# A change to a kernel

A Trainium2 kernel in Tile. Each change is traced through the code before it is run; then its result is given, and at the end why.

## The inputs

From the reference program:

~~~python
D_MODEL = 1024
BATCH = 1
SEQ = 512
DEPTH = 2
GRID_W = 64
CTX_LEN = 256
N_EVEN = (DEPTH + 1) // 2
N_ODD = DEPTH // 2
HEAD_DIM_A = 64
E_A = D_MODEL
HEADS_A = E_A // HEAD_DIM_A
E_B = D_MODEL
LORA_W = 64
LORA_A = 64
SHORT_CONV = 3
E_C = 2 * D_MODEL
CONF_CONV = 31
PROJ_EVEN = 4 * E_A + 4 * E_B
EVEN_SPLITS = [E_A, 2 * E_A, 3 * E_A, 4 * E_A, 4 * E_A + E_B, 4 * E_A + 2 * E_B, 4 * E_A + 3 * E_B]
RMS_EPS = 1e-6
LN_EPS = 1e-5
GN_EPS = 64e-5
kernel_name = "hybrid_rwkv7_shortconv_conformer_dit"
_drawn_inputs = setup_inputs
def setup_inputs(seed: int = 0) -> dict:
    key = jax.random.key(seed)
    ks = iter(jax.random.split(key, 40))
    nrm = lambda shape, s: jax.random.normal(next(ks), shape, jnp.float32) * s
    uni = lambda shape, lo, hi: jax.random.uniform(next(ks), shape, jnp.float32, lo, hi)
    D = D_MODEL
    return {
        "x": nrm((BATCH, SEQ, D), 1.0),
        "c": nrm((BATCH, D), 1.0),
        "ctx": nrm((BATCH, CTX_LEN, D), 1.0),
        "c_ctx": nrm((D,), 1.0),
        "mod_w": nrm((DEPTH, D, 3 * D), 0.5 * D ** -0.5),
        "mod_b": nrm((DEPTH, 3 * D), 0.01),
        "g_pre": 1.0 + nrm((DEPTH, D), 0.02),
        "g_post": 1.0 + nrm((DEPTH, D), 0.02),
        "ev_w_in": nrm((N_EVEN, D, PROJ_EVEN), D ** -0.5),
        "ev_w_out": nrm((N_EVEN, E_A + E_B, D), (E_A + E_B) ** -0.5),
        "ev_mu_rkv": uni((N_EVEN, 3, E_A), 0.0, 1.0),
        "ev_mu_wa": uni((N_EVEN, 2, D), 0.0, 1.0),
        "ev_w0": uni((N_EVEN, 2, E_A), -6.0, -0.5),
        "ev_w1": nrm((N_EVEN, 2, D, LORA_W), D ** -0.5),
        "ev_w2": nrm((N_EVEN, 2, LORA_W, E_A), 0.5 * LORA_W ** -0.5),
        "ev_a0": nrm((N_EVEN, 2, E_A), 0.1),
        "ev_a1": nrm((N_EVEN, 2, D, LORA_A), D ** -0.5),
        "ev_a2": nrm((N_EVEN, 2, LORA_A, E_A), 0.5 * LORA_A ** -0.5),
        "ev_k_k": 0.85 + nrm((N_EVEN, E_A), 0.05),
        "ev_k_a": 1.0 + nrm((N_EVEN, E_A), 0.05),
        "ev_r_k": nrm((N_EVEN, 2, HEADS_A, HEAD_DIM_A), 0.1),
        "ev_lnx_w": 1.0 + nrm((N_EVEN, E_A), 0.02),
        "ev_lnx_b": nrm((N_EVEN, E_A), 0.01),
        "ev_sc_w": nrm((N_EVEN, SHORT_CONV, E_B), SHORT_CONV ** -0.5),
        "od_w_in": nrm((N_ODD, D, 3 * E_C), D ** -0.5),
        "od_dw_w": nrm((N_ODD, CONF_CONV, E_C), CONF_CONV ** -0.5),
        "od_dw_b": nrm((N_ODD, E_C), 0.01),
        "od_ln_w": 1.0 + nrm((N_ODD, E_C), 0.02),
        "od_ln_b": nrm((N_ODD, E_C), 0.01),
        "od_w_out": nrm((N_ODD, E_C, D), E_C ** -0.5),
    }
def setup_inputs(seed=0):
    import zlib
    import numpy as np
    out = dict(_drawn_inputs(seed))
    spreads = {}
    factors = {'mod_b': 3.266,
     'g_pre': 3.867,
     'g_post': 6.965,
     'ev_mu_wa': 3.896,
     'ev_w1': 6.425,
     'ev_w2': 6.448,
     'ev_a0': 7.632,
     'ev_k_k': 22.088,
     'ev_k_a': 2.817,
     'ev_lnx_w': 200.0,
     'ev_lnx_b': 200.0,
     'od_dw_b': 8.0,
     'od_ln_w': 133.541,
     'od_ln_b': 200.0,
     'ctx': 3.237,
     'c_ctx': 7.036}
    for name, (base, spread) in spreads.items():
        noise = np.random.default_rng([zlib.crc32(name.encode()), seed]).standard_normal(out[name].shape)
        drawn = base * np.exp(spread * noise) if base else spread * noise
        out[name] = __import__('jax').numpy.asarray(drawn.astype(out[name].dtype))
    for name, factor in factors.items():
        out[name] = (out[name] * factor).astype(out[name].dtype)
    return out
~~~

## The kernel

This version passes the check below. Parts that the changes do not touch are left out, as marked.

~~~python
import math
from contextlib import ExitStack, nullcontext
import concourse.bass as bass
import concourse.tile as tile
from concourse import mybir
from concourse._compat import with_exitstack
F32 = mybir.dt.float32
F32R = mybir.dt.float32r
AF = mybir.ActivationFunctionType
ALU = mybir.AluOpType
PSUM = bass.MemoryType.PSUM
DRAM = bass.MemoryType.DRAM
P = 128
D = 1024
KT = 8
SEQ = 512
CTX = 256
TOK = CTX + SEQ
NPAIR = 8
CH = 64
NCTX = CTX // CH
NLAT = SEQ // CH
NCH = NCTX + NLAT
EC = 2048
NDFT = 79
NPROD = 119
POOL_SPLIT = ("bg", "zb")
# ... lines 28 to 35 stand in the diff
FILL_Z = (0, 1, 1, 1, 3, 3, 3, 3)
ZR = (slice(0, 64), slice(64, 128))
KAPPA = math.exp(-0.5)
# ... lines 39 to 47 left out
def kernel_body(ctx: ExitStack, tc: tile.TileContext, I: dict, out: bass.AP):
    nc = tc.nc
    V, S, G, T = nc.vector, nc.scalar, nc.gpsimd, nc.tensor
    def mm(o, lhsT, rhs, start, stop):
        return T.matmul(o, lhsT, rhs, start=start, stop=stop)
    def mm3(o, ah, al, bh, bl, start, stop):
        T.matmul(o, ah, bh, start=start, stop=False)
        T.matmul(o, ah, bl, start=False, stop=False)
        T.matmul(o, al, bh, start=False, stop=stop)
    cp = ctx.enter_context(tc.tile_pool(name="cp", bufs=1))
    dp = ctx.enter_context(tc.tile_pool(name="dp", bufs=1, space=DRAM))
    def const(name, shape, dt=F32):
        return cp.tile(shape, dt, tag=name, name=name)
    ident = const("ident", [P, P])
# ... lines 62 to 76 left out
    for gi, grp in enumerate(COLS):
        colt.append(const(f"cols{gi}", [P, sum(n for _, n in grp)]))
        off = 0
        for nm, n in grp:
            colpos[nm] = (gi, off, n)
            off += n
    def col(nm, j, n=1):
        gi, off, _ = colpos[nm]
        return colt[gi][:, off + j : off + j + n]
# ... lines 86 to 89 left out
    modc1 = const("modc1", [P, 24])
    gsc1 = const("gsc1", [P, 8])
    hcol = const("hcol", [P, 80])
# ... lines 93 to 99 stand in the diff
    wo = I["ev_w_out"][0]
    ORDER = list(range(8, 16)) + list(range(8))
    env = {"lo": V}
    def bank(name, tag):
        return ps.tile([P, 512], F32, tag=tag, name=name, bufs=2 if tag in ("at", "zo") else 1)
    def hilo(src, raw, hi, lo, eng=nc.sync):
        if eng:
            eng.dma_start(raw if len(src.shape) == 2 else raw.rearrange("p (k c) -> p k c", c=src.shape[2]), src)
# ... lines 108 to 112 left out
    def outproj(m0, tags, ks, held, early=lambda k: (None, None, None)):
        acc = [[bank(f"o{m0 + m}{n}", tags[2 * m + n]) for n in range(2)] for m in range(2)]
        for k in ks:
            y, yr, ws = early(k)
# ... lines 117 to 121 left out
            else:
                if yr is None:
                    yr = op.tile([P, 256], F32, tag="yr", name=f"yr{m0}_{k}", bufs=4)
# ... lines 125 to 137 left out
    l0, rs = ExitStack(), ExitStack()
# ... lines 139 to 141 left out
    def ps_mm(name):
        flip["mm"] ^= 1
        return ps.tile([P, 512], F32, tag=f"mm{flip['mm']}", name=name)
    def ps_at(name):
        return ps.tile([P, 512], F32, tag="at", name=name, bufs=2)
    cvp = l0.enter_context(tc.tile_pool(name="cvp", bufs=1, reuse_waits="tile"))
# ... lines 148 to 157 stand in the diff
        return t.rearrange("p (c x) -> p c x", x=x)
    def small(name, shape):
        return cvp.tile(shape, F32, tag=name, name=name)
    ones = small("ones", [P, 1])
    G.memset(ones, 1.0)
# ... lines 163 to 169 stand in the diff
    Nt = small("Nt", [P, 16, 32])
    ss6 = small("ss6", [P, 16])
    lorl = [[cvp.tile([P, SEQ], F32R, tag=f"{t}{z}", name=f"{t}{z}") for z in range(2)] for t in ("tanhl", "xal")]
    hlat = tuple(hlp.tile([P, KT, SEQ], F32R, tag=t, name=t) for t in ("hlh", "hll"))
    E0 = w("E", "hctx", F32R).rearrange("p (a k c) -> p a k c", a=2, k=KT)
    hch, hcl = E0[:, 0], E0[:, 1]
    E1 = w("E", "ectx")
    G.memset(sg[:, :, 0:66:65], 0.0)
    uhs = [ps.tile([P, 512], F32, tag=f"uh{i}", name=f"uh{i}") for i in range(2)]
    half = {}
    def hc(nmh, j):
        return hcol[:, half[nmh] + j : half[nmh] + j + 1]
    def start():
        for gi, (grp, tag) in enumerate(zip(COLS, ("P", "kk", "kd", "a"))):
            rw = w(tag, f"rows{gi}")
            n_all = 0
            for nm, n in grp:
                src = colsrc[nm]
                while len(src.shape) > 1:
                    src = src.rearrange("a b -> (a b)" if len(src.shape) == 2 else "a b c -> (a b c)")
# ... lines 190 to 202 left out
        mws = [E1[:, D * q : D * q + D] for q in range(4)] + [w("X", "mw4"), w("O", "mw5")]
        mp = ps.tile([P, 512], F32, tag="zo", name="mp", bufs=2)
        V.memset(mp, 0.0)
        for kt in range(KT):
            for b in range(2):
                mw = mws[(2 * kt + b) % 6]
                nc.sync.dma_start(mw, I["mod_w"][0, kt * P : (kt + 1) * P, b * D : b * D + D])
# ... lines 210 to 216 stand in the diff
            S.activation(rs, ss6[:, j : j + 1], AF.Sqrt, bias=epsr[:, 0:1], scale=1.0 / D)
            V.reciprocal(rs, rs)
            V.tensor_scalar(out=tokt[j], in0=tokt[j], scalar1=rs, scalar2=None, op0=ALU.mult)
        for kt in range(KT):
            for c0, cn in ((0, 1), (257, 2), (771, 1)):
                G.memset(hp[kt][:, c0 : c0 + cn], 0.0)
# ... lines 223 to 228 left out
        mrow = E1[:, 0:512]
# ... lines 230 to 234 left out
        V.tensor_tensor(out=modc0.rearrange("p (q j) b -> p q j b", q=4),
                        in0=mt.rearrange("p (j q x) -> p q j x", j=4, q=4)[:, :, :, 0:2],
                        in1=col("mod_b0", 0, 16).rearrange("p (q j) -> p q j", q=4).unsqueeze(3).to_broadcast([P, 4, 4, 2]),
                        op=ALU.add)
        V.scalar_tensor_tensor(out=gsc0, in0=modc0[:, 8:16, :], scalar=1.0,
                               in1=col("g_pre0", 0, 8).unsqueeze(2).to_broadcast([P, 8, 2]),
                               op0=ALU.add, op1=ALU.mult)
# ... lines 242 to 252 left out
        V.tensor_scalar(out=omu, in0=col("mu_rkv", 0, 24), scalar1=-1.0, scalar2=1.0, op0=ALU.mult, op1=ALU.add)
        V.tensor_scalar(out=hmu, in0=col("mu_rkv", 0, 24), scalar1=0.5, scalar2=None, op0=ALU.mult)
        V.tensor_scalar(out=hka, in0=col("k_a", 0, 8), scalar1=0.5, scalar2=None, op0=ALU.mult)
        V.tensor_scalar(out=oka, in0=hka, scalar1=-1.0, scalar2=1.0, op0=ALU.mult, op1=ALU.add)
# ... lines 257 to 262 left out
    def start_w1():
        w1 = []
        for x, tags in (("w", ("tmp", "tmp")), ("a", ("tmp", "r_"))):
            w1.append([w(t, f"{x}1{b}").rearrange("p (k z r) -> p k z r", k=4, z=2) for b, t in enumerate(tags)])
            for b in range(2):
                for z in range(2):
                    nc.sync.dma_start(w1[-1][b][:, :, z, :],
                                        I[f"ev_{x}1"][0, z, 512 * b : 512 * b + 512].rearrange("(k p) r -> p k r", p=P))
        nc.sync.dma_start(blk, I["blk"])
# ... lines 272 to 280 stand in the diff
        pwc = ps_at("pwc")
        for kt in range(KT):
            h1 = hp[kt][:, 1:771]
            dh = w("AR", f"dh{kt}")[:, 0:770]
            G.tensor_tensor(out=dh, in0=hp[kt][:, 0:770], in1=hp[kt][:, 2:772], op=ALU.add)
            V.scalar_tensor_tensor(out=dh, in0=dh, scalar=0.5, in1=h1, op0=ALU.mult, op1=ALU.subtract)
            for (zi, pl) in ((0, pwl), (1, pal)):
                xw = E1[:, (2 * kt + zi) % 4 * D : (2 * kt + zi) % 4 * D + 770]
# ... lines 289 to 297 left out
        for i, pl in enumerate((pwl, pal)):
# ... lines 299 to 301 left out
            for z in range(2):
                rows, hr, lr = (slice(64 * x, 64 * x + 64) for x in (z, i, 1 - i))
# ... lines 304 to 311 left out
    def load_w(cb, name):
        lo_for(name)
        src = w_in[:, cb * P : (cb + 1) * P].rearrange("(k p) c -> p k c", p=P)
# ... lines 315 to 322 left out
        S.activation(res, pl, AF.Copy, scale=omu[:, j : j + 1])
        V.scalar_tensor_tensor(out=res[:, 1:n], in0=pl[:, 0 : n - 1], scalar=hmu[:, j : j + 1],
                               in1=res[:, 1:n], op0=ALU.mult, op1=ALU.add)
        V.scalar_tensor_tensor(out=res[:, 0 : n - 1], in0=pl[:, 1:n], scalar=hmu[:, j : j + 1],
                               in1=res[:, 0 : n - 1], op0=ALU.mult, op1=ALU.add)
    def project(p, which, rc=None):
        nm = "rkv"[which] + str(p)
        wt = first_w.pop() if nm == "k0" else load_w(which * 8 + p, nm)
        if rc is not None:
            pc = ps_mm("pc" + nm)[:, :CTX]
# ... lines 333 to 346 left out
    def prep_ctx(b, between=None):
        st = state(False, b)
        for which in (1, 2):
            st["rkv"[which]] = t = w("rkv"[which] + "_", "rkv"[which] + st["nm"])
            for p, cs in st["parts"]:
                project(p, which, t[:, cs])
                if between:
                    between()
# ... lines 355 to 366 stand in the diff
        if st is not None and i is not None:
            for x in st["anc"][min(i, len(st["anc"]) - 1)]:
                es.enter_context(tc.issue_after(x))
        return es
    def rsqrt(y, hx, u):
        V.tensor_scalar(out=y.bitcast(I32), in0=hx.bitcast(I32), scalar1=-0.5, scalar2=RMAGIC, op0=ALU.mult, op1=ALU.add)
        for _ in range(3):
# ... lines 374 to 376 left out
    def light(st, an=None):
# ... lines 378 to 383 left out
    def light0(st):
        lat, nm, parts = st["lat"], st["nm"], st["parts"]
        k_, r_ = st["k"], st.get("r")
        if lat:
# ... lines 388 to 395 left out
            for i in range(2):
                rows = slice(64 * i, 64 * i + 64)
# ... lines 398 to 405 left out
        def low_(i, z, name):
            pl = ps_at(name)
            if lat:
                rows = slice(64 * i, 64 * i + 64)
# ... lines 410 to 416 left out
        sq = w("tmp", "sq" + nm)
        for p, cs in parts:
# ... lines 419 to 425 left out
        V.tensor_scalar(out=hx, in0=ct.rearrange("p (a b) -> p a b", b=32)[:, :, 0], scalar1=1e-24, scalar2=0.5,
                        op0=ALU.max, op1=ALU.mult)
# ... lines 428 to 431 left out
        for p, cs in parts:
# ... lines 433 to 438 left out
    bufs = {}
    def buf(tag, st, z=0):
        key = (tag, st["lat"], st["p"] % 2, z)
        if key not in bufs:
            if tag == "E" and not st["lat"]:
                t = E1[:, st["p"] % 2 * 2 * D : st["p"] % 2 * 2 * D + 2 * D]
            else:
                t = w(tag, "%s%d%d%d" % key)
            bufs[key] = t.rearrange("p (h q x) -> p h q x", h=2, q=16) if tag == "E" else ch3(t, P)
        return bufs[key]
    def lightz(st, z):
        lat, nm, parts, low, kk = (st[x] for x in ("lat", "nm", "parts", "low", "kk"))
        k_, r_, bon = st["k"], st.get("r"), st.get("bon")
        pl = low(0, z, f"lw{nm}{z}")
        for p, cs in parts:
# ... lines 454 to 458 left out
        for p, cs in parts:
# ... lines 460 to 466 left out
        S.activation(cumf, cumf, AF.Exp, scale=-0.5 * KAPPA)
        PC = w(f"PC{z}", f"PC{nm}{z}")
# ... lines 469 to 471 left out
        for p, cs in parts:
            V.tensor_scalar(out=kd[:, cs], in0=a[:, cs], scalar1=hka[:, p : p + 1], scalar2=oka[:, p : p + 1],
                            op0=ALU.mult, op1=ALU.add)
        V.tensor_tensor(out=kd, in0=kd, in1=k_, op=ALU.mult)
        if lat:
            p = st["p"]
            bt = w("tmp", "bt" + nm) if z else bon
            G.tensor_scalar(out=bt, in0=kd, scalar1=col("r_k", 8 * z + p), scalar2=None, op0=ALU.mult)
            if z:
                G.tensor_tensor(out=bon, in0=bon, in1=bt, op=ALU.add)
# ... lines 482 to 556 stand in the diff
                pb = ps_at("pbon" + nm)
                mm(pb, blk, bon, True, True)
                V.scalar_tensor_tensor(out=bon, in0=pb, scalar=0.5, in1=v_, op0=ALU.mult, op1=ALU.mult)
        st["po"] = po
        for x in HEAVY[lat]:
            {"A": pa, "B": pb, "N": nt, "V": pv, "O": po}[x]()
    def solve(st):
        nm, E = st["nm"], st["E"]
        Xt = w("X", "X" + nm)
# ... lines 566 to 572 stand in the diff
        for i in range(31, 0, -1):
            c0 = i // 2
            m = 16 - c0
            tv = tmp[:, : i * m].rearrange("p (a b) -> p a b", b=m)
            V.tensor_tensor(out=tv, in0=X[:, :i, i : i + 1].to_broadcast([P, i, m]),
                            in1=Y[:, i : i + 1, c0:].to_broadcast([P, i, m]), op=ALU.mult)
            V.tensor_tensor(out=Y[:, :i, c0:], in0=Y[:, :i, c0:], in1=tv, op=ALU.add)
        R1 = Nt
        R2 = Yt.rearrange("p (a b) -> p a b", b=32)
        V.transpose(R1.rearrange("p q (c r) -> p c r q", r=2), Y.rearrange("p (a b) c -> p c a b", a=2))
        V.transpose(R2, R1)
        Gs = Xt[:, 0:512].rearrange("p (a b) -> p a b", b=32)
# ... lines 585 to 597 stand in the diff
        for q in range(16):
# ... lines 599 to 711 stand in the diff
        proj(wt, pz, hlat)
        g = cvp.tile([P, SEQ], F32, tag="gz", name=f"g{nm}{p}")
        S.activation(g, pz, AF.Tanh, scale=0.5)
        V.scalar_tensor_tensor(out=g, in0=g, scalar=1.0, in1=pz, op0=ALU.add, op1=ALU.mult)
# ... lines 716 to 740 stand in the diff
        project(p, 0)
        gz = gate(p, 24, "za")
        nc.sync.dma_start(psp[p, 3], gz)
    def after(anchor):
        return tc.issue_after(anchor) if anchor is not None else nullcontext()
    def conv_branch(p, an=None):
        anchors = [None if an is None or x is None else an[x] for x in ((0, 2, 4, 6) if p == 7 else CONV_AFTER)]
# ... lines 748 to 757 left out
        V.tensor_tensor(out=cx[:, :, 1:65], in0=ch3(pxb), in1=ch3(cg), op=ALU.mult)
# ... lines 759 to 767 left out
        V.tensor_tensor(out=yb, in0=pbg, in1=yb, op=ALU.mult)
        with after(anchors[3]):
            gz = gate(p, 56, "zb")
        G.tensor_tensor(out=yb, in0=yb, in1=gz, op=ALU.mult)
        nc.sync.dma_start(ysp[8 + p], yb)
    hp = start()
# ... lines 774 to 780 left out
    def rest(n=1):
        for g in range(mv["n"], min(mv["n"] + n, 16)):
            half_, kt = g // 8, g % 8
# ... lines 784 to 786 left out
            for q in range(4):
                u = 4 * half_ + q
                layer, c0 = (0, 2 * D + 512 * u) if u < 2 else (1, 512 * (u - 2))
                nc.gpsimd.dma_start(mws[q], I["mod_w"][layer, kt * P : (kt + 1) * P, c0 : c0 + 512])
            for q in range(4):
                mm(mv["acc"][32 * q : 32 * q + 2, :], s2[:, kt, :], mws[q], kt == 0, kt == KT - 1)
            if kt == KT - 1:
# ... lines 794 to 800 stand in the diff
            for j in range(2):
                T.transpose(mt[:, (2 * b + j) * P : (2 * b + j + 1) * P], row[:, j * P : (j + 1) * P], ident)
        src = mt.rearrange("p (j q x) -> p q j x", j=4, q=4)[:, :, :, 0]
        for dst, u0, n, bias in (((gate0, 0, 2, col("mod_b0", 16, 8)), (modc1[:, 0:8], 2, 2, col("mod_b1", 0, 8)))
                                 if half_ == 0 else ((modc1[:, 8:24], 0, 4, col("mod_b1", 8, 16)),)):
            V.tensor_tensor(out=dst.rearrange("p (q j) -> p q j", q=n), in0=src[:, u0 : u0 + n],
                            in1=bias.rearrange("p (q j) -> p q j", q=n), op=ALU.add)
        if half_ == 0:
# ... lines 809 to 828 left out
    for s in range(12):
        st = sts[s]
# ... lines 831 to 839 left out
        for x in STAGE[s >= 4]:
# ... lines 841 to 855 left out
            elif x == "C":
                conv_branch(s - 3, st["anchor"])
                if s == 10:
                    rs.close()
                    op = rs.enter_context(tc.tile_pool(name="op", bufs=1, reuse_waits="tile", side="right"))
# ... lines 861 to 878 left out
    def early(k):
# ... lines 880 to 883 left out
        y = yr = None
        if i < 4:
            y = w(("kk", "kd", "a", "P")[i], f"ye{k}", F32R)[:, 0:512]
            yr = w(("lw", "k_", "r_", "lw")[i], f"yre{k}")[:, 0:256]
        if tag == "E":
            if not eE:
                e = w("E", "wE", F32R)
                eE.extend([e[:, (2 * j + x) * D : (2 * j + x + 1) * D] for x in range(2)] for j in range(2))
# ... lines 892 to 898 stand in the diff
        lp = l1.enter_context(tc.tile_pool(name="lp", bufs=1, reuse_waits="tile"))
        BUFS = {"wz": 4, "wa": 10, "wb": 10, "pt": 2, "xr": 8, "a": 4, "pr": 2, "raw": 3}
        def lt(tag, name, dt=F32):
            return (lq if tag in ("xr", "pr") else lp).tile([P, 512 if tag in ("a", "pr") else D], dt, tag=tag, name=name,
                                                            bufs=BUFS[tag])
        def split(src, name, tag):
# ... lines 905 to 962 left out
        lq = rs.enter_context(tc.tile_pool(name="lq", bufs=1, reuse_waits="tile", side="right"))
# ... lines 964 to 973 left out
        V.tensor_tensor(out=dfl, in0=dfw, in1=dfh, op=ALU.subtract)
# ... lines 975 to 1072 left out
        for n in range(2):
# ... lines 1074 to 1076 left out
            def go(j, m):
                yh, yl = ys[j]
                ms = slice(m * P, (m + 1) * P)
                wh, wl = (t[:, (j % 2) * 512 : (j % 2) * 512 + 512] for t in wf[j // 2])
                mm3(acc[m], yh[:, ms], yl[:, ms], wh, wl, j == 0, j == 15)
            for j in range(16):
                if j % 2 == 0:
                    src = w2[j * P : (j + 2) * P, sl].rearrange("(a p) c -> p a c", p=P)
# ... lines 1085 to 1107 left out
    rs.close()
def _consts():
    import numpy as np
    f = np.float32
    ident = np.eye(P, dtype=f)
    blk = np.zeros((P, P), f)
    blk[:64, :64] = 1
# ... lines 1115 to 1129 stand in the diff
    unit = (np.arange(32)[None, :, None] == 2 * np.arange(16)[None, None, :] + lane % 32 // 16).astype(f)
    n = NDFT
    t = np.arange(64)
    q = np.arange(31)
    fwd = np.zeros((NPROD, 64))
    ker = np.zeros((NPROD, 31))
    inv = np.zeros((64, NPROD))
    fwd[0], ker[0], inv[:, 0] = 1, 1, 1.0 / n
    for k in range(1, (n + 1) // 2):
        th = 2 * np.pi * k / n
        xr, xi = np.cos(th * t), -np.sin(th * t)
        gr, gi = np.cos(th * (15 - q)), -np.sin(th * (15 - q))
        yr, yi = 2 * np.cos(th * t) / n, -2 * np.sin(th * t) / n
# ... lines 1143 to 1152 left out
    return {"ident": ident, "blk": blk, "ctr": ident - blk / f(64), "maskE": m, "scm": scm, "unit": unit,
            "dfw": np.concatenate([fwd.T, fwd.T], 0).astype(f), "dft": ker.T.astype(f).copy(),
            "dbe": dbe.astype(f), "dinv": inv.T.astype(f).copy()}
# ... lines 1156 to 1158 left out
def kernel(**inputs):
    import numpy as _np
    import concourse.bacc as _bacc
# ... lines 1162 to 1168 stand in the diff
    for name, a in every.items():
        a = _np.ascontiguousarray(a)
        arrays[f"in_{name}_dram"] = a
        aps[name] = nc.dram_tensor(f"in_{name}_dram", a.shape, _mybir.dt.from_np(a.dtype), kind="ExternalInput").ap()
    out = nc.dram_tensor("out_0_dram", (1, SEQ, D), F32, kind="ExternalOutput").ap()
# ... lines 1174 to 1177 left out
~~~

## The check

Each version is built for the chip and then run in the instruction-level simulator with its race detector on. The run must end, and the outputs must be finite and agree with the reference within bounds. A version can fail by a data race, a semaphore race, a deadlock, NaN or inf, wrong values, a read of memory that it has not written, or a refusal by the build. The simulator fills memory that was never written with NaN and refuses most reads of bytes that still belong to an earlier tile. Tile gives a tile its slot at its first write; tiles of one tag take their slots in the order in which the code first writes them, while other ready work may be reordered; a deadlock over slots is found when the kernel is built. The race detector takes semaphore waits and drains, with what follows from them, as order. Queue order serves between TensorE's matmuls and transposes, except in the row-tile case below; on another engine it does not order a compute instruction's write after an earlier compute instruction's read, whatever the distance. It also counts as data races, when nothing orders them, two engines on one PSUM bank and 32-partition quadrant, reads included; two matmuls from different row tiles of one tiling mode into one bank and quadrant; and two Pool instructions in which different Q7 cores both read or both write the same 16 partitions, the cores being counted from each operand's start partition. A wait on an engine's compute instruction covers its earlier compute instructions. Most reads of SBUF or PSUM bytes last written under another tensor's name are refused, padding included.

## Change 1, to the kernel above

~~~diff
--- before.py
+++ after.py
@@ -28,8 +28,7 @@
 LIGHT_AFTER = ((0, None, 0), (None, 1, 4))
 HEAVY_AFTER = ((3, None, 3, 2), (5, None, None, None))
 CONV_AFTER = (0, 2, 7, 6)
-PA_ORDER = (((0, 0), (1, 1), (0, 1), (1, 0)),
-            ((0, 1), (1, 0), (1, 1), (0, 0)))
+PA_ORDER = ((0, 1), (1, 0), (1, 1), (0, 0))
 HEAVY = ("VBOAN", "ANBV")
 STAGE = ("OFPLSH", "OSPLHFC")
 FILL_R = (0, 0, 2, 3, 4, 4, 4, 4)
@@ -93,7 +92,7 @@
     ysp = dp.tile([16, P, SEQ], F32, tag="ysp", name="ysp")
     psp = dp.tile([NPAIR, 4, P, SEQ], F32, tag="psp", name="psp")
     x1d = dp.tile([4, P, D], F32, tag="x1d", name="x1d")
-    h0d = dp.tile([NPAIR, P, 2, P], F32, tag="h0d", name="h0d")
+    h0d = dp.tile([NPAIR, P, P], F32, tag="h0d", name="h0d")
     gvd = dp.tile([2, D], F32, tag="gvd", name="gvd")
     ps = ctx.enter_context(tc.tile_pool(name="ps", bufs=1, space=PSUM))
     w_in = I["ev_w_in"][0]
@@ -148,10 +147,10 @@
     hlp = rs.enter_context(tc.tile_pool(name="hlp", bufs=1, reuse_waits="tile", side="right"))
     wp = rs.enter_context(tc.tile_pool(name="wp", bufs=2, reuse_waits="tile", side="right"))
     wk = l0.enter_context(tc.tile_pool(name="wk", bufs=1, reuse_waits="tile"))
-    NBUF = {"tmp": 3, "bon": 3, "AR": 6, "BK": 2, "BKt": 4, "UV": 4, "E": 2, "PC0": 4, "PC1": 4, "rnq": 2,
+    NBUF = {"tmp": 3, "bon": 3, "AR": 6, "BK": 2, "BKt": 4, "UV": 2, "E": 2, "PC0": 4, "PC1": 4, "rnq": 2,
             "H": 2}
-    SIZE = {"AR": D, "BK": D, "BKt": D, "UV": D, "O": D, "X": D, "E": 4 * D, "P": 528, "H": 256, "HP": 256,
-            "h0": 256, "lw": 256, "PC0": 8, "PC1": 8, "rnq": 48, "xtmp": 256}
+    SIZE = {"AR": D, "BK": 1536, "BKt": D, "UV": 2 * D, "O": D, "X": D, "E": 4 * D, "P": 528, "H": 256, "HP": 256,
+            "h0": 256, "lw": 256, "PC0": 8, "PC1": 8, "rnq": 48, "xtmp": 136}
     def w(tag, name, dt=F32):
         return wk.tile([P, SIZE.get(tag, 512)], dt, tag=tag, name=name, bufs=NBUF.get(tag, 1))
     def ch3(t, x=CH):
@@ -163,7 +162,7 @@
     omu, hmu, hka, oka = (small(n, [P, k]) for n, k in (("omu", 24), ("hmu", 24), ("hka", 8), ("oka", 8)))
     blk = small("blk", [P, P])
     ctr = small("ctr", [P, P])
-    maskE = small("maskE", [P, 2, P])
+    maskE = small("maskE", [P, 3, P])
     scm = small("scm", [P, NLAT * 66])
     sg = small("sg", [P, NLAT, 66])
     cx = small("cx", [P, NLAT, 66])
@@ -210,7 +209,7 @@
                 for q in (2 * b, 2 * b + 1):
                     mm(mp[32 * q : 32 * q + 2, :], s2[:, kt, :], mw[:, q % 2 * 512 : q % 2 * 512 + 512],
                        kt == 0, kt == KT - 1)
-        hp = [w(t, f"hp{k}") for k, t in enumerate(("UV", "UV", "BKt", "BKt", "BKt", "BKt", "BK", "BK"))]
+        hp = [w(t, f"hp{k}")[:, 0:D] for k, t in enumerate(("UV", "UV", "BKt", "BKt", "BKt", "BKt", "BK", "BK"))]
         for j in range(6):
             rs = ss6[:, 8 + j : 9 + j]
             S.activation(hp[7], tokt[j], AF.Square, accum_out=ss6[:, j : j + 1])
@@ -272,9 +271,6 @@
         nc.sync.dma_start(ctr, I["ctr"])
         nc.sync.dma_start(maskE, I["maskE"])
         nc.sync.dma_start(scm, I["scm"])
-        zt = w("xtmp", "zt")
-        G.memset(zt, 0.0)
-        nc.sync.dma_start(h0d.rearrange("j p z x -> p j (z x)"), zt.unsqueeze(1).to_broadcast([P, NPAIR, 2 * P]))
         return w1
     def lora(hp, w1, between):
         pwl, pal = (ps.tile([P, 512], F32, tag="zo", name=n, bufs=2) for n in ("pwl", "pal"))
@@ -355,12 +351,12 @@
         return st
     def prep_lat(p):
         st = state(True, p)
-        st["H"] = w("h0", f"h0_{p}").rearrange("p (z x) -> p z x", z=2)
+        st["H"] = w("h0", f"h0_{p}")[:, 0:P].rearrange("p (z x) -> p z x", z=2)
         for which in (1, 2, 0):
             t = w("rkv"[which] + "_", "rkv"[which] + st["nm"])
             nc.sync.dma_start(t, psp[p, which])
             st["rkv"[which]] = t
-        nc.sync.dma_start(st["H"], h0d[p])
+        nc.sync.dma_start(st["H"], h0d[p].rearrange("p (z x) -> p z x", z=2))
         return st
     def anchored(st, i):
         es = ExitStack()
@@ -482,75 +478,84 @@
                 G.tensor_tensor(out=bon, in0=bon, in1=r_, op=ALU.mult)
         V.scalar_tensor_tensor(out=a, in0=a, scalar=1.0, in1=kk, op0=ALU.add, op1=ALU.mult)
         AR = ch3(w("AR", f"AR{nm}{z}"), P)
-        BK = ch3(w("BK", f"BK{nm}{z}"), P)
+        BK = ch3(w("BK", f"BK{nm}{z}"), 3 * CH)
         kka, ba, kdc, Pr, iPr = ch3(kk), ch3(a), ch3(kd), cum, iP
         if z:
             Pr, iPr = Pr[:, ::-1, :], iP[:, ::-1, :]
             kka, ba = kka[:, :, ::-1], ba[:, :, ::-1]
         if not lat:
-            for hs in (slice(0, 64), slice(64, 128)):
-                V.memset(AR[hs, :, 64 - hs.start : 128 - hs.start], 0.0)
-                V.scalar_tensor_tensor(out=AR[hs, :, hs], in0=kka[hs], scalar=-1.0, in1=Pr[hs, :, 0:CH],
-                                       op0=ALU.mult, op1=ALU.mult)
+            V.scalar_tensor_tensor(out=AR[:, :, 0:CH], in0=kka, scalar=-1.0, in1=Pr[:, :, 0:CH],
+                                   op0=ALU.mult, op1=ALU.mult)
         else:
             V.scalar_tensor_tensor(out=AR[:, :, 0:CH], in0=kka, scalar=-1.0, in1=Pr[:, :, 0:CH],
                                    op0=ALU.mult, op1=ALU.mult)
             Pi = Pr[:, :, 1:65]
             V.tensor_tensor(out=AR[:, :, CH:], in0=ch3(r_), in1=Pi[:, :, ::-1] if z else Pi, op=ALU.mult)
-        V.scalar_tensor_tensor(out=BK[:, :, ZR[z]], in0=ba, scalar=0.5, in1=iPr, op0=ALU.mult, op1=ALU.mult)
-        V.tensor_tensor(out=BK[:, :, ZR[1 - z]], in0=kdc, in1=iPr[:, :, ::-1] if z else iPr, op=ALU.mult)
+        V.scalar_tensor_tensor(out=BK[:, :, ZR[1]], in0=ba, scalar=0.5, in1=iPr, op0=ALU.mult, op1=ALU.mult)
+        V.tensor_tensor(out=BK[:, :, ZR[0]], in0=kdc, in1=iPr[:, :, ::-1] if z else iPr, op=ALU.mult)
+        S.copy(BK[ZR[1], :, P:], BK[ZR[1], :, ZR[0]])
         st["AR"].append(AR)
         st["BK"].append(BK)
-    def hq(t, rs):
-        return t[rs].rearrange("p (h c) x -> p h c x", h=2)
+    def pinned():
+        prev = []
+        def go(o, lhsT, rhs, start=True, stop=True, op=mm):
+            e = op(o, lhsT, rhs, start, stop)
+            if prev:
+                tc.add_manual_dep(e.ins, prev[-1].name,
+                                  mybir.DependencyInfo(mybir.DependencyClass.NoSync, mybir.DependencyReason.DATA),
+                                  reason="written order")
+            prev[:] = [e.ins]
+            return e
+        return go
+    def tr(o, a, idn, start, stop):
+        return T.transpose(o, a, idn)
+    def kb(BK, h, c):
+        return BK[ZR[h], c, h * CH : h * CH + P]
     def heavy(st, an=None):
         ha = (None,) * 4 if an is None else HEAVY_AFTER[an["lat"]]
         lat, nm = st["lat"], st["nm"]
         v_ = st["v"]
-        UV = [buf("UV", st, z) for z in range(2)]
+        UV = buf("UV", st)
         E = buf("E", st)
         st["UV"], st["E"], st["BKt"] = UV, E, [buf("BKt", st, z) for z in range(2)]
         def pa():
-            for gi, (z, g) in enumerate(PA_ORDER[lat]):
-                with anchored(an, ha[gi]):
+            for gi, (z, g) in enumerate(PA_ORDER if lat else ((0, 0), (1, 0))):
+                with anchored(an, ha[gi if lat else 2 * gi]):
                     AR, BK = st["AR"][z], st["BK"][z]
-                    u0 = z * NLAT + 4 * g
-                    if not lat:
-                        pa_ = ps_at(f"pa{nm}{z}{g}")
-                        for c in range(4):
-                            mm(pa_[:, c * P : c * P + P], BK[:, 4 * g + c, :], AR[:, 4 * g + c, :], True, True)
-                        V.tensor_tensor(out=E[:, :, u0 : u0 + 4, :], in0=pa_.rearrange("p (c h x) -> p h c x", c=4, h=2),
-                                        in1=maskE[:, z, 0:CH].unsqueeze(1).unsqueeze(1).to_broadcast([P, 2, 4, CH]),
-                                        op=ALU.mult)
-                        continue
-                    pas = [ch3(ps_at(f"pa{nm}{z}{g}{h}"), P) for h in range(2)]
-                    for c in range(4):
+                    m, x = (4, P) if lat else (8, CH)
+                    c0 = m * g
+                    pas = [ch3(ps_at(f"pa{nm}{z}{g}{h}"), x) for h in range(2)]
+                    go = pinned()
+                    for c in range(m):
                         for h in range(2):
-                            hs = slice(64 * h, 64 * h + 64)
-                            mm(pas[h][:, c, :], BK[hs, 4 * g + c, :], AR[hs, 4 * g + c, :], True, True)
+                            go(pas[h][:, c, :], kb(BK, h, c0 + c), AR[ZR[h], c0 + c, 0:x])
                     for h in range(2):
-                        V.tensor_tensor(out=E[:, h, u0 : u0 + 4, :], in0=pas[h],
-                                        in1=maskE[:, z : z + 1, :].to_broadcast([P, 4, P]), op=ALU.mult)
+                        V.tensor_tensor(out=E[:, h, z * NLAT + c0 : z * NLAT + c0 + m, :], in0=pas[h],
+                                        in1=maskE[:, z * (1 + h) : z * (1 + h) + 1, 0:x].to_broadcast([P, m, x]), op=ALU.mult)
         def pb():
-            for z, g in ((0, 0), (1, 1), (0, 1), (1, 0)):
-                pb = ps_at(f"pb{nm}{z}{g}")
-                for c in range(4):
-                    st["last"] = T.transpose(pb[:, c * P : (c + 1) * P], st["BK"][z][:, 4 * g + c, :], ident).ins
-                S.copy(st["BKt"][z][:, 4 * g : 4 * g + 4, :], ch3(pb, P))
+            for z in range(2):
+                pbs = [ch3(ps_at(f"pb{nm}{z}{h}")) for h in range(2)]
+                go = pinned()
+                for c in range(NLAT):
+                    for h in range(2):
+                        go(pbs[h][:, c, :], kb(st["BK"][z], h, c), ident[ZR[h], ZR[h]], op=tr)
+                for h in range(2):
+                    S.copy(st["BKt"][z][:, :, ZR[h]], pbs[h])
         def nt():
+            for h in range(2):
+                for b in range(2):
+                    rs = slice(64 * (1 - h) + 32 * b, 64 * (1 - h) + 32 * b + 32)
+                    S.copy(Nt[rs], E[rs, h, :, 32 * b : 32 * b + 32])
+        def pv():
+            pv = ch3(ps_at(f"pv{nm}"))
+            for c in range(NLAT):
+                for h in range(2):
+                    mm(pv[ZR[h], c, :], v_[ZR[h], c * CH : (c + 1) * CH], ctr[ZR[h], ZR[h]], True, True)
             for z in range(2):
-                for b in range(2):
-                    rs = slice(64 * z + 32 * b, 64 * z + 32 * b + 32)
-                    S.copy(hq(Nt, rs), E[rs, :, z * NLAT : (z + 1) * NLAT, 32 * b : 32 * b + 32])
-        def pv():
-            for g in range(2):
-                pv = ps_at(f"pv{nm}{g}")
-                for c in range(4):
-                    for z in range(2):
-                        mm(pv[ZR[1 - z], c * P : (c + 1) * P], v_[:, (4 * g + c) * CH : (4 * g + c + 1) * CH], ctr,
-                           True, True)
-                for z in range(2):
-                    S.copy(UV[z][ZR[1 - z], 4 * g : 4 * g + 4, :], ch3(pv[ZR[1 - z]], P))
+                for h in range(2):
+                    src = pv[ZR[h]].rearrange("p (j c) x -> p j c x", j=2)
+                    dst = UV[ZR[h], z * NLAT : (z + 1) * NLAT, ZR[h]].rearrange("p (j c) x -> p j c x", j=2)
+                    S.copy(dst, src if lat or not z else src[:, :, ::-1, :])
         def po():
             if lat:
                 bon = st["bon"]
@@ -566,7 +571,7 @@
         X = Xt.rearrange("p (a b) -> p a b", b=32)
         Yt = w("Y", "Y" + nm)
         Y = Yt.rearrange("p (a b) -> p a b", b=16)
-        tmp = w("xtmp", "xtmp" + nm)[:, 0:256]
+        tmp = w("xtmp", "xtmp" + nm)
         nc.sync.dma_start(Y, I["unit"])
         V.transpose(X.rearrange("p (r s) t -> p t r s", r=2),
                     Nt.rearrange("p q t -> p t q").unsqueeze(2).to_broadcast([P, 32, 2, 16]))
@@ -585,13 +590,13 @@
         for z in range(2):
             for b in range(2):
                 rs = slice(64 * z + 32 * b, 64 * z + 32 * b + 32)
-                S.copy(E[rs, :, z * NLAT : (z + 1) * NLAT, 32 * b : 32 * b + 32], hq(R1, rs))
+                S.copy(E[rs, 1 - z, :, 32 * b : 32 * b + 32], R1[rs])
         pg = px = uhs[1]
         top = [slice(64 * z, 64 * z + 32) for z in range(2)]
         low = [slice(64 * z + 32, 64 * z + 64) for z in range(2)]
         for q in range(16):
             for z in range(2):
-                mm(pg[low[z], q * 32 : q * 32 + 32], E[top[z], q // 8, z * NLAT + q % 8, 32:64], R2[top[z], q, :],
+                mm(pg[low[z], q * 32 : q * 32 + 32], E[top[z], 1 - z, q, 32:64], R2[top[z], q, :],
                    True, True)
         for z in range(2):
             S.copy(Gs[low[z]], ch3(pg[low[z]], 32))
@@ -599,113 +604,100 @@
             for z in range(2):
                 mm(px[top[z], q * 32 : q * 32 + 32], Gs[low[z], q, :], R1[low[z], q, :], True, True)
         for z in range(2):
-            S.copy(E[top[z], :, z * NLAT : (z + 1) * NLAT, 32:64], hq(ch3(px, 32), top[z]))
+            S.copy(E[top[z], 1 - z, :, 32:64], ch3(px[top[z]], 32))
+    cmm = pinned()
     def chain_ctx(st, i):
         UV, E, BKt, AR, PC = (st[x] for x in ("UV", "E", "BKt", "AR", "PC"))
         nm, b, uh, H = st["nm"], st["p"], uhs[0], st.get("H")
-        Hn = w("H", f"H{nm}_{i}").rearrange("p (j z x) -> p j z x", j=2, z=2)
+        def four(t):
+            return t[:, 0:256].rearrange("p (k x) -> p k x", x=CH)
+        Hn = four(w("H", f"H{nm}_{i}"))
         st["H"] = Hn
         zo = ps.tile([P, 512], F32, tag="zo", name=f"zo{nm}_{i}", bufs=2)
-        jz = [(j, z, 4 * j + (3 - i if z else i)) for j in range(2) for z in range(2)]
-        def at(t, rows, j, h):
-            return t[rows, j * P + CH * h : j * P + CH * h + CH]
-        for j in range(2):
-            for h in range(2):
-                for z in range(2):
-                    c = jz[2 * j + z][2]
-                    e_ = mm(at(zo, ZR[z], j, h), E[ZR[1 - z], h, z * NLAT + c, :], UV[z][ZR[1 - z], c, ZR[h]],
-                            j == 0 and h == 0, i == 0 and j == 1 and h == 1)
+        kzh = [(2 * z + j, z, 4 * j + (3 - i if z else i), h) for j in range(2) for z in range(2) for h in range(2)]
+        zz, uz, u4 = four(zo), four(zo[:, 256:512]), four(uh)
         if i:
-            for j in range(2):
-                for h in range(2):
-                    for z in range(2):
-                        c = jz[2 * j + z][2]
-                        mm(at(zo, ZR[z], j, h), AR[z][:, c, ZR[h]], H[:, j, z, :], False, j == 1 and h == 1)
-        Zs, uz = cx.rearrange("p c x -> p (c x)")[:, 0:256], zo[:, 256:512]
-        S.copy(Zs, zo[:, 0:256])
-        for j in range(2):
-            for h in range(2):
-                for z in range(2):
-                    mm(at(uz, ZR[z], j, h), E[ZR[z], h, z * NLAT + jz[2 * j + z][2], :], at(Zs, ZR[z], j, h), True, True)
-        for z in range(2):
-            u_ = S.copy(UV[z][ZR[z]].rearrange("p (j c) x -> p j c x", j=2)[:, :, 3 - i if z else i, :],
-                        ch3(uz[ZR[z]], P))
-        u4 = uh[:, 0:256].rearrange("p (j z x) -> p j z x", j=2, z=2)
-        for j, z, c in jz:
-            for h in range(2):
-                mm(u4[ZR[h], j, z, :], BKt[z][:, c, ZR[h]], UV[z][:, c, ZR[h]], True, True)
-        def pc(j, z, i):
-            q = 4 * (1 - j if z else j) + i
-            return PC[z][:, q : q + 1]
-        for j, z, c in jz:
+            for k, z, c, h in kzh[::-1]:
+                cmm(zz[ZR[1 - h], k, :], AR[z][ZR[h], c, 0:CH], H[ZR[h], k, :], k == 3, False)
+        for k, z, c, h in kzh:
+            e_ = cmm(zz[ZR[1 - h], k, :], E[ZR[h], h, z * NLAT + c, :], UV[ZR[h], 4 * k + i, ZR[h]],
+                     not i and k == 0, k == 3)
+        Zs = four(cx.rearrange("p c x -> p (c x)"))
+        S.copy(Zs, zz)
+        for k, z, c, h in kzh:
+            cmm(uz[ZR[1 - h], k, :], E[ZR[1 - h], h, z * NLAT + c, :], Zs[ZR[1 - h], k, :])
+        for h in range(2):
+            u_ = S.copy(UV[ZR[1 - h], i::4, ZR[h]], uz[ZR[1 - h]])
+        for k, z, c, h in kzh[::-1]:
+            cmm(u4[ZR[h], k, :], BKt[z][:, c, ZR[h]], UV[:, 4 * k + i, ZR[h]])
+        def pc(k, i):
+            return PC[k // 2][:, 4 * (1 - k % 2 if k // 2 else k % 2) + i :][:, 0:1]
+        for k in range(4):
             if i == 0:
-                h_ = V.tensor_scalar(out=Hn[:, j, z, :], in0=u4[:, j, z, :], scalar1=pc(j, z, i), scalar2=None, op0=ALU.mult)
+                h_ = V.tensor_scalar(out=Hn[:, k, :], in0=u4[:, k, :], scalar1=pc(k, i), scalar2=None, op0=ALU.mult)
             else:
-                h_ = V.scalar_tensor_tensor(out=Hn[:, j, z, :], in0=u4[:, j, z, :], scalar=pc(j, z, i),
-                                       in1=st["HP"][:, j, z, :], op0=ALU.mult, op1=ALU.add)
+                h_ = V.scalar_tensor_tensor(out=Hn[:, k, :], in0=u4[:, k, :], scalar=pc(k, i),
+                                            in1=st["HP"][:, k, :], op0=ALU.mult, op1=ALU.add)
         st.setdefault("anc", []).append([e_.ins, u_.ins, h_.ins])
         if i == NCTX - 1:
-            for hs in ZR:
-                for j in range(2):
-                    nc.sync.dma_start(h0d[2 * b + j, hs, :, hs], Hn[hs, j])
+            for j in range(2):
+                nc.sync.dma_start(h0d[2 * b + j].rearrange("p (z x) -> p z x", z=2), Hn[:, j::2, :])
         else:
-            st["HP"] = w("HP", f"HP{nm}_{i}").rearrange("p (j z x) -> p j z x", j=2, z=2)
-            for j in range(2):
-                for z in range(2):
-                    S.activation(st["HP"][:, j, z, :], Hn[:, j, z, :], AF.Copy, scale=pc(j, z, i + 1))
+            st["HP"] = four(w("HP", f"HP{nm}_{i}"))
+            for k in range(4):
+                S.activation(st["HP"][:, k, :], Hn[:, k, :], AF.Copy, scale=pc(k, i + 1))
     def scale_H(st, H, i):
-        t = w("HP", f"HP{st['nm']}_{i}").rearrange("p (z x) -> p z x", z=2)
+        t = w("HP", f"HP{st['nm']}_{i}")[:, 0:P].rearrange("p (z x) -> p z x", z=2)
         for z in range(2):
             S.activation(t[:, z, :], H[:, z, :], AF.Copy, scale=st["PC"][z][:, i : i + 1])
         return t
     def chain_lat(st, i):
         nm, p = st["nm"], st["p"]
         UV, E, BKt, AR, PC = st["UV"], st["E"], st["BKt"], st["AR"], st["PC"]
-        uh, nch = uhs[0], NLAT
+        uh, nch = ch3(uhs[0]), NLAT
         if i == 0:
             st["HP"] = scale_H(st, st["H"], 0)
-            st["O"] = buf("O", {"lat": True, "p": 0})
+            st["O"] = ch3(w("O", f"O{nm}"))
         H, HP = st["H"], st["HP"]
         cs = (i, nch - 1 - i)
         O = st["O"]
-        zo = ps.tile([P, 2, P], F32, tag="zo", name=f"zo{nm}_{i}", bufs=2)
-        hz = [(h, z) for h in range(2) for z in range(2)]
+        zo = ps.tile([P, 4, CH], F32, tag="zo", name=f"zo{nm}_{i}", bufs=2)
+        hz = [(h, z) for z in range(2) for h in range(2)]
+        oc = (2, 3) if i < nch // 2 else (3, 2)
+        for h, z in hz[::-1]:
+            m0_ = cmm(zo[ZR[1 - h], z, :], AR[z][ZR[h], cs[z], 0:CH], H[ZR[h], z, :], z == 1, False)
+        st.setdefault("anchor", []).append(m0_.ins)
         for h, z in hz:
-            m0_ = mm(zo[ZR[z], 0, ZR[h]], E[ZR[1 - z], h, z * nch + cs[z], 0:CH], UV[z][ZR[1 - z], cs[z], ZR[h]],
-                     h == 0, False)
-        st.setdefault("anchor", []).append(m0_.ins)
-        for z in range(2):
-            mm(zo[ZR[z], 0, :], AR[z][:, cs[z], 0:CH], H[:, z, :], False, True)
-        Zs = O[:, 4 + i % 2, :]
-        S.copy(Zs, zo[:, 0, :])
+            cmm(zo[ZR[1 - h], z, :], E[ZR[h], h, z * nch + cs[z], 0:CH], UV[ZR[h], z * nch + cs[z], ZR[h]],
+                False, z == 1)
+        Zs = O[:, 8 + 2 * (i % 2) : 10 + 2 * (i % 2), :]
+        S.copy(Zs, zo[:, 0:2, :])
         for h, z in hz:
-            mm(uh[ZR[z], ZR[h]], E[ZR[z], h, z * nch + cs[z], 0:CH], Zs[ZR[z], ZR[h]], True, True)
-        for z in range(2):
-            mm(zo[ZR[z], 1, :], AR[z][:, cs[z], CH:], H[:, z, :], True, False)
-        for z in range(2):
-            u_ = S.copy(UV[z][ZR[z], cs[z], :], uh[ZR[z], 0:P])
+            cmm(uh[ZR[1 - h], z, :], E[ZR[1 - h], h, z * nch + cs[z], 0:CH], Zs[ZR[1 - h], z, :])
+        for h, z in hz:
+            cmm(zo[ZR[1 - h], oc[z], :], AR[z][ZR[h], cs[z], CH:], H[ZR[h], z, :], z == 0, False)
+        for h in range(2):
+            u_ = S.copy(UV[ZR[1 - h], i : 2 * nch - i : 2 * nch - 1 - 2 * i, ZR[h]], uh[ZR[1 - h], 0:2, :])
         h_ = None
         if i < nch - 1:
+            for h, z in hz[::-1]:
+                cmm(uh[ZR[h], 2 + z, :], BKt[z][:, cs[z], ZR[h]], UV[:, z * nch + cs[z], ZR[h]])
+            Hn = w("H", f"H{nm}_{i}")[:, 0:P].rearrange("p (z x) -> p z x", z=2)
             for z in range(2):
-                for h in range(2):
-                    o = 256 + z * P + h * CH
-                    mm(uh[ZR[h], o : o + CH], BKt[z][:, cs[z], ZR[h]], UV[z][:, cs[z], ZR[h]], True, True)
-            Hn = w("H", f"H{nm}_{i}").rearrange("p (z x) -> p z x", z=2)
-            for z in range(2):
-                h_ = V.scalar_tensor_tensor(out=Hn[:, z, :], in0=uh[:, 256 + z * P : 256 + (z + 1) * P],
+                h_ = V.scalar_tensor_tensor(out=Hn[:, z, :], in0=uh[:, 2 + z, :],
                                             scalar=PC[z][:, i : i + 1], in1=HP[:, z, :], op0=ALU.mult, op1=ALU.add)
             st["H"] = Hn
             if i < nch - 2:
                 st["HP"] = scale_H(st, Hn, i + 1)
         st.setdefault("anc", []).append([x.ins for x in (m0_, u_, h_) if x is not None])
         for h, z in hz:
-            mm(zo[ZR[z], 1, ZR[h]], E[:, h, z * nch + cs[z], CH:], UV[z][:, cs[z], ZR[h]], False, h == 1)
+            cmm(zo[ZR[1 - h], oc[z], :], E[:, h, z * nch + cs[z], CH:], UV[:, z * nch + cs[z], ZR[h]],
+                False, z == 1)
         if i < nch // 2:
-            for z in range(2):
-                S.copy(O[ZR[1 - z], i, :], zo[ZR[z], 1, :])
+            S.copy(O[:, i : nch - i : nch - 1 - 2 * i, :], zo[:, 2:4, :])
         else:
-            o = O[:, nch - 1 - i, :]
-            V.tensor_tensor(out=o, in0=zo[:, 1, :], in1=o, op=ALU.add)
+            o = O[:, nch - 1 - i : i + 1 : 2 * i + 1 - nch, :]
+            V.tensor_tensor(out=o, in0=zo[:, 2:4, :], in1=o, op=ALU.add)
     def gate(p, cb, nm):
         wt = load_w(cb + p, f"{nm}{p}")
         pz = ps_mm(f"p{nm}{p}")
@@ -716,25 +708,23 @@
         return g
     def finish(st):
         p, Osb = st["p"], st["O"]
-        O2 = Osb[:, 0:4, :]
-        O3 = O2.rearrange("p c (h x) -> p (c h) x", x=CH)
+        O3 = Osb[:, 0:8, :]
         sq = w("tmp", f"osq{p}")
         rw = wk.tile([P, 32], F32, tag="orq", name=f"orq{p}")
-        S.activation(sq, O2.rearrange("p c x -> p (c x)"), AF.Square)
+        S.activation(ch3(sq), O3, AF.Square)
         V.tensor_reduce(rw[:, 0:8], ch3(sq), mybir.AxisListType.X, ALU.add)
         V.tensor_scalar(out=rw[:, 0:8], in0=rw[:, 0:8], scalar1=0.5 / CH, scalar2=0.5 * GN_EPS, op0=ALU.mult, op1=ALU.add)
         rsqrt(rw[:, 8:16], rw[:, 0:8], rw[:, 16:24])
         V.tensor_tensor(out=O3, in0=O3, in1=rw[:, 8:16].unsqueeze(2).to_broadcast([P, 8, CH]), op=ALU.mult)
         po = ps.tile([P, 512], F32, tag="zo", name=f"po{p}", bufs=2)
-        for c in range(4):
-            T.transpose(po[:, c * P : (c + 1) * P], Osb[:, c, :], ident)
-        po4 = po.rearrange("p (c r x) -> p c r x", c=4, r=2)
+        go = pinned()
+        for c in range(NLAT):
+            for h in range(2):
+                go(po[ZR[h], c * CH : (c + 1) * CH], O3[ZR[1 - h], c, :], ident[ZR[1 - h], ZR[1 - h]])
         gz = w("tmp", f"gz{p}")
         nc.sync.dma_start(gz, psp[p, 3])
         oT = st["bon"]
-        for b, src in enumerate((po4[:, :, 1, :], po4[:, ::-1, 0, :])):
-            o = ch3(oT[:, 256 * b : 256 * b + 256])
-            V.scalar_tensor_tensor(out=o, in0=src, scalar=hc("lnx_w", p), in1=o, op0=ALU.mult, op1=ALU.add)
+        V.scalar_tensor_tensor(out=oT, in0=po, scalar=hc("lnx_w", p), in1=oT, op0=ALU.mult, op1=ALU.add)
         V.scalar_tensor_tensor(out=oT, in0=oT, scalar=hc("lnx_b", p), in1=gz, op0=ALU.add, op1=ALU.mult)
         (nc.gpsimd if p == 7 else nc.sync).dma_start(ysp[p], oT)
     def fill(p):
@@ -794,7 +784,7 @@
                 rested(half_, mv["acc"])
         mv["n"] += n
     def rested(half_, acc):
-        row = w("xtmp", f"mrow{half_}")
+        row = w("HP", f"mrow{half_}")
         mt = ps_at(f"mr{half_}")
         for b in range(2):
             S.copy(row, acc[:, 256 * b : 256 * b + 256])
@@ -892,7 +882,7 @@
             hl = eE.pop(0)
         else:
             hl = [w(tag, f"we{k}{x}", F32R) for x in "hl"]
-        return y, yr, [w("BK", f"wre{k}")] + hl
+        return y, yr, [w("BK", f"wre{k}")[:, 0:D]] + hl
     acc0 = outproj(0, ("mm0", "mm1", "at", "at"), ORDER, held, early)
     l0.close()
     with ExitStack() as l1:
@@ -1115,15 +1105,16 @@
     blk[64:, 64:] = 1
     i = np.arange(64)[:, None]
     j = np.arange(64)[None, :]
-    m = np.zeros((P, 2, P), f)
-    for half in range(2):
-        r = slice(64 * half, 64 * half + 64)
-        m[r, 0, :64] = i < j
-        m[r, 0, 64:] = i <= j
-    m[64:, 1, :64] = i < j
-    m[64:, 1, 64:] = 63 - i >= j
-    m[:64, 1, :64] = i > 63 - j
-    m[:64, 1, 64:] = i >= j
+    m = np.zeros((P, 2, 2, P), f)
+    for h in range(2):
+        k, b = (slice(64 * x, 64 * x + 64) for x in (h, 1 - h))
+        m[:, h, 0, :64] = np.tile(i < j, (2, 1))
+        m[:, h, 0, 64:] = np.tile(i <= j, (2, 1))
+        m[b, h, 1, :64] = i < j
+        m[b, h, 1, 64:] = 63 - i >= j
+        m[k, h, 1, :64] = i > 63 - j
+        m[k, h, 1, 64:] = i >= j
+    m = np.stack([m[:, 0, 0], m[:, 0, 1], m[:, 1, 1]], 1)
     scm = np.ones((P, NLAT * 66), f)
     scm[:, ::66] = 0
     lane = np.arange(P)[:, None, None]
@@ -1162,7 +1153,7 @@
     import concourse.tile as _tile
     from concourse import mybir as _mybir
     from concourse.bass_utils import run_bass_kernel_spmd as _run
-    nc = _bacc.Bacc("TRN2", target_bir_lowering=False, num_devices=1, dynamic_dma_scratch_size=8192)
+    nc = _bacc.Bacc("TRN2", target_bir_lowering=False, num_devices=1, dynamic_dma_scratch_size=4096)
     arrays, aps = {}, {}
     every = {name: _np.ascontiguousarray(inputs[name]) for name in _INS}
     every.update(_consts())
~~~

### Trace

1. The diff in order.
 - PA_ORDER is lat-only.
 - h0d becomes [8,P,P].
 - UV goes from 4 buffers of D to 2 of 2D, BK from 1024 to 1536 columns, xtmp from 256 to 136.
 - maskE gets 3 planes, and hp tiles are cut to D.
 - The zero fill of h0d is gone; prep_lat reads the compact state.
 - BK rows become 3×64 with a copy, and AR in ctx loses its zeros.
 - pinned, tr and kb are new.
 - pa, pb, nt and pv are rewritten, and `st["last"]` is dropped.
 - solve indexes E by `1 - z`.
 - chain_ctx, chain_lat and finish are rewritten around a head h.
 - mrow moves to HP, wre is cut to D, and DMA scratch goes from 8192 to 4096.

2. BK layout. Columns 0:64 hold k and 64:128 hold b. `S.copy(BK[ZR[1], :, P:], BK[ZR[1], :, ZR[0]])` puts k in 128:192 for partitions 64:128. kb with h=0 reads partitions 0:64, columns 0:128 (k,b); with h=1 it reads partitions 64:128, columns 64:192 (b,k). Every byte read is written, and 8·192 = 1536 fits. Matmul output rows ZR[h] are therefore k and ZR[1-h] are b.

3. Do the masks follow? Plane `z * (1 + h)` gives 0, 0, 1, 2, and the stack is m[:,0,0], m[:,0,1], m[:,1,1]. For z=1 the k rows have i > 63-j, then i >= j; the b rows have i < j, then 63-i >= j. k is in natural time and b reversed, so each is right. At z=0 both heads share plane 0, which is the same on both 64-row halves. The planes match.

4. pa and pb against the row-tile rule. Head h contracts over partitions ZR[h] and writes only pas[h] or pbs[h], separate banks. Lat: 4·128 = 512 columns; ctx: 8·64 = 512. pb takes in [64,128] and identity [64,64] to out [128,64], copied to BKt columns ZR[h]. Two "at" slots are live at once, and each is released by its V or S reader. No quadrant meets two row tiles in flight.

5. pv writes pv[ZR[h]] from partitions ZR[h]. UV gets V at rows ZR[h], columns ZR[h]. In ctx with z=1, UV[8+4j+i] = V[4j+3-i] through `::-1`, which matches c = 4j+3-i. The chain later fills U at ZR[1-h], columns ZR[h].

6. Solve. Nt rows ZR[1-h] take E[.., h, all 16 q], so half z means head 1-z, as the write-backs say. pg goes from quadrant 0 to 1 and 2 to 3, px the other way. xtmp: i·m peaks at i=17, m=8, which is 136; i=15 gives 135, i=16 gives 128, i=19 gives 133. 136 is exactly enough.

7. chain_ctx flags, by trip. i=0: k runs 0,2,1,3; start falls on k=0, once for each h, and clears the bank on ZR[1-h]; later k find clear bits and overwrite. i=1 to 3: the reversed AR loop opens with k=3, start set for both h, and the E products accumulate; stop comes on k=3, last. The Trainium skill's PSUM page says first_mm clears the bank over the written quadrants, and nothing here is cleared half-summed.

8. Could uz collide with zz? zz quadrants ZR[1-h] are written by row tile h and uz writes the same quadrants from row tile 1-h, in one bank. The uz matmuls read Zs, which `S.copy(Zs, zz)` makes from all zz results. PE to S to PE is a semaphore chain, so the writes are ordered. Reuse of the slot waits for the U copies that read uz.

9. Decay and state. pc with k=3 gives z=1, j=1, q=i; with k=2, q=4+i, the old index. Hn[:, j::2] is k=j and j+2, thus z=0,1. Four ctx groups times two j fill all eight h0d entries over 128×128, so the removed zero fill has no remaining reader. prep_lat reads exactly those bytes.

10. chain_lat. The reversed hz starts z=1 on each h, and z=0 overwrites clear bits. After Zs is taken, r products start on z=0 and overwrite z=1; the K=128 products add to both. That later clear covers the whole bank on those quadrants, where only the consumed columns 0:2 hold results.
 Slices: UV i=0 gives 0,15; i=3 gives 3,12; i=7 gives 7,8. O i=0 gives 0,7; i=3 gives 3,4; i=4 gives 3,4 with oc swapped to (3,2); i=7 gives 0,7. The add has one PSUM input. First trips write before any add reads.

11. finish. Rows ZR[1-h] of O hold head h; `go` defaults to mm with the matching identity block, out = O3.T in ZR[h]. Row tile 1-h alone writes ZR[h]. Time is natural in all eight chunks, so one add to bon suffices. O is a new tile per pair in one slot; it previously was one shared tile, so finish had to precede the next pair already.

12. Does mrow in HP block? It needs 256 columns and HP has them. If it falls between chain steps, it waits for HP_i's V reader, which depends on uh and PC. The manual edges all point back to earlier code, so among themselves they form no cycle. Where rest is called is left out.

13. UV with 2 buffers: hp0 and hp1 fill both and are released after lora, as BKt already required. Each UV now holds both z, so capacity is unchanged.

14. Bytes per partition: BK +2·512·4 = +4096, maskE +512, xtmp −480, scratch −4096, net +32. The total cannot be formed from the printed lines. The printed gpsimd DMAs move [128,512] in contiguous rows; the skill's nine-descriptors-per-engine figure suits a transfer of 128 such rows, which is small for the ring. Hidden readers of `st["last"]`, or UV-tagged weights in early, cannot be judged.

15. Weighing: the riskiest rewritten access is uz against zz in one bank from opposite row tiles, closed by `S.copy(Zs, zz)`. Flags, masks and strides all agree. What remains is 32 bytes of space, the smaller scratch and unseen readers. The forecast is a pass.

Verdict before the run: it passes the check (chance of passing: 77 in 100).

### Result

The version passed the check.

## Why change 1 passed

A near version was refused by the build:

~~~text
AssertionError: matmul: the stationary operand (lhsT) lowers to [[1024, 64], [-64, 2], [1, 64]], which must be a [K, M] pattern with exactly one free dimension (got 3 dims including the partition dim); slice or rearrange lhsT so its free dims merge (the compiler back end: "RHS AP can only have one free dimension")
  line 567, in heavy: {"A": pa, "B": pb, "N": nt, "V": pv, "O": po}[x]()
  line 541, in pb: go(pbs[h][:, c, :], kb(st["BK"][z], h, c), ident[ZR[h], ZR[h]], op=tr)
  line 501, in go: e = op(o, lhsT, rhs, start, stop)
  line 510, in tr: return T.transpose(o, a, idn)
~~~

From that version to this one (the hunks that bear on the fault; 11 others are left out):

~~~diff
--- before.py
+++ after.py
@@ -150,6 +150,6 @@
     NBUF = {"tmp": 3, "bon": 3, "AR": 6, "BK": 2, "BKt": 4, "UV": 2, "E": 2, "PC0": 4, "PC1": 4, "rnq": 2,
             "H": 2}
-    SIZE = {"AR": D, "BK": D, "BKt": D, "UV": 2 * D, "O": D, "X": D, "E": 4 * D, "P": 528, "H": 256, "HP": 256,
-            "h0": 256, "lw": 256, "PC0": 8, "PC1": 8, "rnq": 48, "xtmp": 256}
+    SIZE = {"AR": D, "BK": 1536, "BKt": D, "UV": 2 * D, "O": D, "X": D, "E": 4 * D, "P": 528, "H": 256, "HP": 256,
+            "h0": 256, "lw": 256, "PC0": 8, "PC1": 8, "rnq": 48, "xtmp": 136}
     def w(tag, name, dt=F32):
         return wk.tile([P, SIZE.get(tag, 512)], dt, tag=tag, name=name, bufs=NBUF.get(tag, 1))
@@ -479,5 +479,5 @@
         V.scalar_tensor_tensor(out=a, in0=a, scalar=1.0, in1=kk, op0=ALU.add, op1=ALU.mult)
         AR = ch3(w("AR", f"AR{nm}{z}"), P)
-        BK = ch3(w("BK", f"BK{nm}{z}"), P)
+        BK = ch3(w("BK", f"BK{nm}{z}"), 3 * CH)
         kka, ba, kdc, Pr, iPr = ch3(kk), ch3(a), ch3(kd), cum, iP
         if z:
@@ -494,4 +494,5 @@
         V.scalar_tensor_tensor(out=BK[:, :, ZR[1]], in0=ba, scalar=0.5, in1=iPr, op0=ALU.mult, op1=ALU.mult)
         V.tensor_tensor(out=BK[:, :, ZR[0]], in0=kdc, in1=iPr[:, :, ::-1] if z else iPr, op=ALU.mult)
+        S.copy(BK[ZR[1], :, P:], BK[ZR[1], :, ZR[0]])
         st["AR"].append(AR)
         st["BK"].append(BK)
@@ -510,6 +511,5 @@
         return T.transpose(o, a, idn)
     def kb(BK, h, c):
-        t = BK[ZR[h], c, :]
-        return t.rearrange("p (q x) -> p q x", q=2)[:, ::-1, :] if h else t
+        return BK[ZR[h], c, h * CH : h * CH + P]
     def heavy(st, an=None):
         ha = (None,) * 4 if an is None else HEAVY_AFTER[an["lat"]]
~~~

The place that could most easily break is the head-1 operand. For both heads, matmul output rows `ZR[h]` must hold k and `ZR[1 - h]` must hold b, so head 1 needs the order b, k while BK stores k, b.

The near version got that order with `rearrange("p (q x) -> p q x", q=2)[:, ::-1, :]` on 128-column chunks. This lowers to the message's `[[1024, 64], [-64, 2], [1, 64]]`: 64 partitions, then two free dims. Stepping back 64 columns after each 64-column run cannot merge into one step. `pb` passes this view through `tr` to `T.transpose`, and the build refused it as the stationary operand.

The passing version widens chunks to `3 * CH` = 192 columns (8·192 = 1536). `S.copy(BK[ZR[1], :, P:], BK[ZR[1], :, ZR[0]])` repeats k at columns 128:192 on partitions 64:128. `kb` then returns `h * CH : h * CH + P`, which is 0:128 for head 0 and 64:192 for head 1. Each is one contiguous run of 128, with the same row order the masks expect, and `pa` uses the same view.

The deciding rule, exactly one free dimension for lhsT, comes from the message.

The trace in hindsight. Step 2 is the deciding one: it recounts the 192-column chunk, the duplicated k and both heads' slices correctly. It proves only that the bytes are written and in order; it never tests lhsT against the one-free-dimension rule, the limit the layout serves. Steps 7, 8 and 10 close the real flag and row-tile risks. Step 6's peak of 136 and step 14's net of +32 bytes recount correctly. Steps 12 and 14 left open where `rest` is called, the space total, and hidden readers of `st["last"]`; the pass settles these for the build and simulator only. Whether the smaller DMA scratch suffices on a chip is not run.

To carry over. When a change reorders column blocks of a stationary matmul or transpose operand through a view, write out its lowered pattern and check that the free dims merge into one. If a copied block replaces the view, check that it is written on exactly the partitions and columns the slice reads.
